# A change to a kernel

A Trainium2 kernel in raw Bass. Each change is traced through the code before it is run; then its result is given, and at the end why.

## The inputs

From the reference program:

~~~python
D_MODEL = 1024
BATCH = 1
SEQ = 256
DEPTH = 2
N_EVEN = (DEPTH + 1) // 2
N_ODD = DEPTH // 2
MIX_WIDTH = D_MODEL
HEAD_DIM = 64
GMLP_GROUPS = 4
GMLP_CHUNK = 128
GMLP_DIM = MIX_WIDTH // 2 // GMLP_GROUPS
GMLP_WIDTH = GMLP_GROUPS * GMLP_DIM
MOBA_HEADS = (MIX_WIDTH // 2) // HEAD_DIM
MOBA_WIDTH = MOBA_HEADS * HEAD_DIM
MOBA_BLOCK = 256
MOBA_TOPK = 3
MOBA_Q_BLOCK = 64
ROPE_THETA = 500000.0
ROPE_DIM = HEAD_DIM // 4
SB_HEADS = MIX_WIDTH // HEAD_DIM
SB_Q_BLOCK = 128
PEER_HEADS = 8
PEER_NKEYS = 128
PEER_NEXPERTS = PEER_NKEYS * PEER_NKEYS
PEER_DKEY = 256
PEER_TOPK = 16
PEER_TOKEN_CHUNK = 128
EVEN_IN = 2 * GMLP_WIDTH + 3 * MOBA_WIDTH
ODD_IN = 3 * SB_HEADS * HEAD_DIM
EPS = 1e-6
kernel_name = "hybrid_gmlp_moba_stickbreak_peer"
_drawn_inputs = setup_inputs
def setup_inputs(seed: int = 0) -> dict:
    key = jax.random.key(seed)
    ks = jax.random.split(key, 20)
    nrm = jax.random.normal
    f32 = jnp.float32
    D = D_MODEL
    return {
        "x": nrm(ks[0], (BATCH, SEQ, D), f32),
        "c": nrm(ks[1], (BATCH, D), f32),
        "w_mod": nrm(ks[2], (DEPTH, D, 6 * D), f32) * (0.5 * D ** -0.5),
        "b_mod": nrm(ks[3], (DEPTH, 6 * D), f32) * 0.02,
        "norm_mix": 1.0 + 0.02 * nrm(ks[4], (DEPTH, D), f32),
        "norm_ffn": 1.0 + 0.02 * nrm(ks[5], (DEPTH, D), f32),
        "even_w_in": nrm(ks[6], (N_EVEN, D, EVEN_IN), f32) * D ** -0.5,
        "gmlp_v_gain": 1.0 + 0.02 * nrm(ks[7], (N_EVEN, GMLP_GROUPS, GMLP_DIM), f32),
        "gmlp_w_s": nrm(ks[8], (N_EVEN, GMLP_GROUPS, GMLP_CHUNK, GMLP_CHUNK), f32) * GMLP_CHUNK ** -0.5,
        "gmlp_b_s": 1.0 + 0.02 * nrm(ks[9], (N_EVEN, GMLP_GROUPS, GMLP_CHUNK), f32),
        "moba_q_gain": 1.0 + 0.02 * nrm(ks[10], (N_EVEN, HEAD_DIM), f32),
        "moba_k_gain": 1.0 + 0.02 * nrm(ks[11], (N_EVEN, HEAD_DIM), f32),
        "even_w_out": nrm(ks[12], (N_EVEN, MIX_WIDTH, D), f32) * MIX_WIDTH ** -0.5,
        "odd_w_in": nrm(ks[13], (N_ODD, D, ODD_IN), f32) * D ** -0.5,
        "odd_w_out": nrm(ks[14], (N_ODD, MIX_WIDTH, D), f32) * MIX_WIDTH ** -0.5,
        "peer_w_q": nrm(ks[15], (DEPTH, D, PEER_HEADS * PEER_DKEY), f32) * D ** -0.5,
        "peer_subkeys": nrm(ks[16], (DEPTH, PEER_HEADS, 2, PEER_NKEYS, PEER_DKEY // 2), f32) * (PEER_DKEY // 2) ** -0.5,
        "peer_u": nrm(ks[17], (DEPTH, PEER_NEXPERTS, D), f32) * D ** -0.5,
        "peer_v": nrm(ks[18], (DEPTH, PEER_NEXPERTS, D), f32),
    }
def setup_inputs(seed=0):
    import zlib
    import numpy as np
    out = dict(_drawn_inputs(seed))
    spreads = {}
    factors = {'gmlp_v_gain': 4.157, 'gmlp_b_s': 3.329, 'moba_q_gain': 5.358, 'moba_k_gain': 5.675}
    for name, (base, spread) in spreads.items():
        noise = np.random.default_rng([zlib.crc32(name.encode()), seed]).standard_normal(out[name].shape)
        drawn = base * np.exp(spread * noise) if base else spread * noise
        out[name] = __import__('jax').numpy.asarray(drawn.astype(out[name].dtype))
    for name, factor in factors.items():
        out[name] = (out[name] * factor).astype(out[name].dtype)
    return out
~~~

## The kernel

This version passes the check below. Parts that the changes do not touch are left out, as marked.

~~~python
from contextlib import ExitStack
import numpy as np
import concourse.bass as bass
from concourse import mybir
D, T, P = 1024, 256, 128
C = D // P
TT = T // P
HEADS, TOPK, NKEYS = 8, 16, 128
SLOTS = HEADS * TOPK
MODC = 6 * C
HALF = NKEYS // 2
GROUP = 4
EVEN_T, ODD_T, OUT_T, WQ_T = 20, 24, 8, 16
GM = 4
# ... lines 15 to 18 left out
RAW, PAIRS = 4, MODC // 2
class Count:
    def __init__(self):
        self.n = 0
    def add(self, k=1):
        self.n += k
        return self.n
class Body:
    def __init__(self, eng, sem):
        self.eng, self.sem, self.n = eng, sem, 0
    def seq(self, ins):
# ... lines 30 to 37 stand in the diff
class Tile:
    def __init__(self, first, dyn=0):
        self.st, self.dyn = first, dyn
        self.slot, self.pair = first % RAW, first % 2
    def count(self, k=0):
        return self.st + k + self.dyn
# ... lines 44 to 47 left out
def program(nc, A, O):
# ... lines 49 to 51 left out
    with ctx:
        def sb(name, shape, dt=f32):
            return ctx.enter_context(nc.sbuf_tensor(name, shape, dt))
        def sem(name):
            return ctx.enter_context(nc.semaphore(name))
        arena = sb("arena", [P, NKEYS * T])
        raw = sb("raw", [P, RAW, D])
        whi, wlo = sb("whi", [P, 2, D], f32r), sb("wlo", [P, 2, D], f32r)
        mhi, mlo = sb("mhi", [P, C, T], f32r), sb("mlo", [P, C, T], f32r)
# ... lines 61 to 73 stand in the diff
        modt = sb("modt", [P, MODC])
        modt8 = sb("modt8", [P, 8])
        gainA = sb("gainA", [P, C])
        small = sb("small", [P, 64])
        def carve(at):
            place = [at]
            def take(*shape, dt=f32):
                n = int(np.prod(shape))
# ... lines 82 to 86 left out
                if len(shape) == 2:
                    v = v.rearrange("p (a b) -> p a b", a=shape[0])
                elif len(shape) == 3:
                    v = v.rearrange("p (a b c) -> p a b c", a=shape[0], b=shape[1])
                elif len(shape) == 4:
                    v = v.rearrange("p (a b c d) -> p a b c d", a=shape[0], b=shape[1], c=shape[2])
                return v
# ... lines 94 to 103 stand in the diff
        vt, sd = high(T), high(T)
        qk_raw, qk, vbuf = high(2, 2, T), high(2, 2, T), high(2, TT, P)
        sqqk, rstd, qn, rot = high(2, T), high(2, T), high(2, T), high(2, T)
# ... lines 107 to 112 stand in the diff
        scores = carve(AFTER_NORM)[0](HEADS, TT, 2, P)
        qT = carve(AFTER_NORM + 4096)[0](2 * HEADS, T)
        high, at_high = carve(AFTER_NORM + 4096)
        cur, cur2 = high(TT, 2, P), high(TT, 2, P)
        v16, i16 = high(TT, 2, TOPK), high(TT, 2, TOPK, dt=u32)
        cand, cand2 = high(TT, TOPK, TOPK), high(TT, TOPK, TOPK)
        best, pos = high(TT, TOPK), high(TT, TOPK, dt=u32)
        posA, posB = high(TT, TOPK, dt=u32), high(TT, TOPK, dt=u32)
# ... lines 121 to 125 left out
        bank = [ctx.enter_context(nc.psum_tensor(f"bank{b}", [P, 512], f32)) for b in range(8)]
        def stream_bank(t):
            return bank[4 + t.slot][:, 0:T]
        const_in, mix_in, subk_in = sem("const_in"), sem("mix_in"), sem("subk_in")
        raw_in = [sem(f"raw_in{s}") for s in range(RAW)]
        mod_in = [sem(f"mod_in{s}") for s in range(4)]
        mod_used = sem("mod_used")
        hi_done, lo_done, tile_done = sem("hi_done"), sem("lo_done"), sem("tile_done")
        act_evac = sem("act_evac")
        ghi_done, glo_done = sem("ghi_done"), sem("glo_done")
# ... lines 136 to 142 stand in the diff
        qsq, qss, qvar, qsd, qn_ready, qrot, qk_ready = (sem(n) for n in (
            "qsq", "qss", "qvar", "qsd", "qn_ready", "qrot", "qk_ready"))
        z_ready, s_sub, s_exp, p_ready, pT_ready, a_ready, yp_ready, y_ready = (sem(n) for n in (
            "z_ready", "s_sub", "s_exp", "p_ready", "pT_ready", "a_ready", "yp_ready", "y_ready"))
        z_ln, sp_ready, cum_ready = sem("z_ln"), sem("sp_ready"), sem("cum_ready")
        sc_ready, sc_used, best_ready, bexp, gates_ready, routeT, route_ready = (sem(n) for n in (
            "sc_ready", "sc_used", "best_ready", "bexp", "gates_ready", "routeT", "route_ready"))
        y_copied, yT_ready, out_done = sem("y_copied"), sem("yT_ready"), sem("out_done")
# ... lines 151 to 164 left out
        def _(sp):
            def load(t, src):
                if t.has(RAW):
                    sp.wait_ge(lo_done, t.count(1 - RAW))
                sp.dma_start(raw[:, t.slot, :], src).then_inc(raw_in[t.slot], 16)
            def load_all(src, first, count, body=RAW):
                with sp.Fori(0, count // body) as i:
                    for s in range(body):
                        load(Tile(first + s, i * body), src[i * body + s])
# ... lines 174 to 180 stand in the diff
                for s in range(RAW):
                    load(Tile(b["proj"] + s), proj[s])
                if l:
                    sp.wait_ge(x_ready, 16)
                mix = [(maskKQ, "maskKQ"), (negU, "negU"), (negones, "negones")] if l else [
                    (vg.rearrange("p a b -> p (a b)"), "v_gain"), (bs.rearrange("p a b -> p (a b)"), "b_s"),
                    (wsT, "wsT"), (gmask, "gmask"), (blk64, "blk64"), (rotM, "rotM"), (ropeC, "ropeC"),
                    (ropeS, "ropeS"), (maskQK, "maskQK"), (small[:, 0:2], "qk_gain")]
                for dst, name in mix:
                    src = A[name].broadcast_to([P, GM * P]) if name in ("v_gain", "b_s") else A[name]
                    sp.dma_start(dst, src).then_inc(mix_in, 16)
                sp.dma_start(subk, A["subkeys"][l]).then_inc(subk_in, 16)
# ... lines 193 to 198 left out
            sp.wait_ge(x_ready, 32)
            sp.dma_start(O["y"], xT[:, :, :]).then_inc(out_done, 16)
            sp.wait_ge(out_done, 16)
        MIX0, MIX1 = 16 * 10, 16 * 13
        @block.gpsimd
        def _(pool):
            body = Body(pool, pool_own)
            def load_mod(l, q, dyn=0):
                total = l * PAIRS + q
                if total >= 4 or not isinstance(dyn, int):
                    pool.wait_ge(mod_used, 2 * (total - 3 + dyn))
# ... lines 210 to 215 stand in the diff
            for l in range(LAYERS):
                pool.wait_ge(route_ready, l + 1)
                def onehots(g, dyn):
                    total = l * 128 + g
                    if total >= 2 or not isinstance(dyn, int):
                        pool.wait_ge(w_done, total - 1 + dyn)
                    body.seq(pool.tensor_tensor(
                        oneI[:, total % 2, :, :], iota[:, :].unsqueeze(1).broadcast_to([P, GROUP, NKEYS]),
                        slotI16[:, GROUP * (g % 4):GROUP * (g % 4) + GROUP].unsqueeze(2).broadcast_to(
                            [P, GROUP, NKEYS]), ALU.subtract))
                    pool.tensor_scalar(oneI[:, total % 2, :, :], oneI[:, total % 2, :, :].bitcast(f32), 0.0, None,
                                       ALU.is_equal).then_inc(oneI_done, 1)
                def keys16(i):
                    body.seq(pool.tensor_copy(slotI16[:, :], slotI[:, bass.ds(16 * i, 16)]))
                for half in range(2):
                    keys16(0)
                    for s in range(4):
                        onehots(64 * half + s, 0)
                    body.end()
                    with pool.Fori(1, 16) as i:
                        keys16(i)
                        for s in range(4):
                            onehots(64 * half + s, 4 * i)
# ... lines 239 to 244 stand in the diff
                        for s in range(4):
                            load_mod(1, s, 4 * i)
        @block.scalar
        def _(act):
            own = Count()
            def hi(t):
                act.wait_ge(raw_in[t.slot], t.loaded())
                if t.has(2):
                    act.wait_ge(tile_done, t.count(-1))
                act.activation(whi[:, t.pair, :], raw[:, t.slot, :], ACT.Copy).then_inc(hi_done, 1)
            def evac(t, out, func=ACT.Copy, scale=1.0):
                act.wait_ge(tile_done, t.count(1))
# ... lines 257 to 259 left out
                act.activation(out, src, func, scale=scale).then_inc(act_evac, 1)
            def norm(k):
                if k == 0:
                    act.wait_ge(const_in, 16 * 7)
                else:
                    act.wait_ge(x_ready, 8 * k)
                act.activation(sq, xT[:, :, :], ACT.Square).then_inc(sq_ready, 1)
                act.wait_ge(var_ready, k + 1)
                act.activation(sd, vt, ACT.Sqrt).then_inc(sd_ready, 1)
                for half in range(2):
                    act.wait_ge(h_ready, 2 * k + half + 1)
# ... lines 271 to 277 stand in the diff
                pj = b["proj"]
                outs = []
                if l == 0:
                    outs += [(gv[:, :, g, :], ACT.Gelu_apprx_tanh, 1.0) for g in range(GM)]
                    outs += [(uT[:, g, :], ACT.Gelu_apprx_tanh, 1.0) for g in range(GM)]
                pairs = 4 if l == 0 else 8
                for p in range(pairs):
                    q_to = qk_raw if l == 0 else qk
# ... lines 286 to 291 stand in the diff
                    if 2 <= s < len(outs) + 2:
                        k = s - 2 - first
                        if k >= 6:
                            act.wait_ge(y_ready, 4 * l + k // 3 - 1)
                        evac(Tile(pj + s - 2), *outs[s - 2])
                for s in range(first + 3):
# ... lines 298 to 301 left out
                for p in range(pairs):
                    s, e = first + 3 * p + 3, 4 * l + p + 1
                    step(s)
                    if l == 0:
# ... lines 306 to 312 left out
                        act.activation(pr, st_, ACT.Exp, scale=0.125).then_inc(s_exp, 1)
                        for h in range(2):
                            act.wait_ge(pT_ready, 2 * p + h + 1)
                            act.activation(aT[:, h, :], bank[h][:, 0:384], ACT.Copy).then_inc(a_ready, 1)
                    else:
# ... lines 318 to 322 left out
                        act.wait_ge(act_own, own.add())
                        act.activation(pr, pr, ACT.Exp, scale=-1.0).then_inc(act_own, 1)
                        act.wait_ge(act_own, own.add())
                        act.activation(pr, pr, ACT.Ln, bias=1.0).then_inc(z_ln, 1)
                        step(s + 2)
                        for h in range(2):
                            act.wait_ge(cum_ready, 2 * p + h + 1)
                            act.activation(aT[:, h, :], bank[h][:, 0:384], ACT.Exp).then_inc(a_ready, 1)
                    act.wait_ge(yp_ready, e)
                    c = (GM if l == 0 else 0) + p
                    act.activation(yT[:, c, :], bank[2][:, 0:T], ACT.Copy).then_inc(y_ready, 1)
# ... lines 334 to 336 left out
                act.activation(mhi[:, :, :], yT, ACT.Copy).then_inc(mhi_ready, 1)
# ... lines 338 to 366 left out
                act.activation(bestS, bestS, ACT.Exp).then_inc(bexp, 1)
                with act.Fori(HALF // 4, NKEYS // 4) as i:
                    for s in range(4):
                        u_step(s, 4 * i)
                for s in range(NKEYS - 2, NKEYS):
                    evac(Tile(b["u"] + s), arena[:, s * T:(s + 1) * T], ACT.Gelu_apprx_tanh)
                for half in range(2):
# ... lines 374 to 384 stand in the diff
                                   ACT.Copy).then_inc(y_copied, 1)
        @block.vector
        def _(dve):
            own = Count()
            def seq(ins):
                ins.then_inc(dve_own, 1)
                dve.wait_ge(dve_own, own.add())
            def lo(t):
                dve.wait_ge(hi_done, t.count(1))
                dve.tensor_tensor(wlo[:, t.pair, :], raw[:, t.slot, :], whi[:, t.pair, :].bitcast(f32),
                                  ALU.subtract).then_inc(lo_done, 1)
            def mod_pair(total, col, dyn=0):
                dve.wait_ge(mod_in[total % 4], 16 * (total // 4 + 1) + 4 * dyn)
# ... lines 398 to 404 stand in the diff
            def norm(l, w):
                k = 2 * l + w
                sh, sc = 3 * C * w, 3 * C * w + C
                seq(dve.scalar_tensor_tensor(gainA[:, :], modv[:, l, sc:sc + C], 1.0, norms[:, l, w, :], ALU.add,
                                             ALU.mult))
                dve.wait_ge(ss_ready, k + 1)
                dve.tensor_scalar(vt, bank[2][:, 0:T], 1.0 / D, EPS, ALU.mult, ALU.add).then_inc(var_ready, 1)
# ... lines 412 to 419 left out
                for half in range(2):
                    cs = slice(4 * half, 4 * half + 4)
                    dve.wait_ge(mhi_ready, 5 * l + 3 * w + half + 1)
                    dve.tensor_tensor(mlo[:, cs, :], hf[:, cs, :], mhi[:, cs, :].bitcast(f32),
                                      ALU.subtract).then_inc(m_ready, 1)
# ... lines 425 to 431 stand in the diff
            mod_add(0, 0, 2 * C, modt)
            for l in range(LAYERS):
                b = base[l]
                norm(l, 0)
# ... lines 436 to 444 left out
                if l == 0:
# ... lines 446 to 453 left out
                    dve.tensor_scalar(small[:, 8:16], small[:, 8:16], 1.0 / P, EPS, ALU.mult,
                                      ALU.add).then_inc(gvar, 1)
# ... lines 456 to 461 left out
                    dve.tensor_tensor(vn, vn, vg.unsqueeze(1).broadcast_to([P, TT, GM, P]),
                                      ALU.mult).then_inc(vn_ready, 1)
# ... lines 464 to 477 left out
                first = 8 if l == 0 else 0
                for p in range(pairs):
                    s, e = first + 3 * p + 3, 4 * l + p + 1
                    step(s)
                    if l == 0:
                        dve.wait_ge(qss, p + 1)
                        dve.tensor_scalar(sqqk, bank[3][:, :].rearrange("p (a b) -> p a b", a=2), 1.0 / HEAD, EPS,
                                          ALU.mult, ALU.add).then_inc(qvar, 1)
# ... lines 486 to 498 left out
                        dve.tensor_tensor(qk[:, p % 2, :, :], qk[:, p % 2, :, :], rot, ALU.add).then_inc(qk_ready, 1)
# ... lines 500 to 520 left out
                    else:
                        step(s + 1)
                        dve.wait_ge(z_ln, p + 1)
                        for h in range(2):
                            dve.scalar_tensor_tensor(st_[:, h, :], bank[h][:, 0:384], 0.0, pr[:, h, :], ALU.max,
                                                     ALU.add).then_inc(sp_ready, 1)
# ... lines 527 to 533 left out
                dve.tensor_tensor(mlo[:, :, :], yT, mhi[:, :, :].bitcast(f32), ALU.subtract).then_inc(m_ready, 1)
                for s in range(OUT_T + 2):
                    if s < OUT_T:
                        lo(Tile(b["out"] + s))
                    if s >= 2:
                        t, c = Tile(b["out"] + s - 2), s - 2
                        dve.wait_ge(tile_done, t.count(1))
                        dve.scalar_tensor_tensor(xT[:, c, :], stream_bank(t), modv[:, l, 2 * C + c:2 * C + c + 1],
                                                 xT[:, c, :], ALU.mult, ALU.add).then_inc(x_ready, 1)
                norm(l, 1)
                with dve.Fori(0, WQ_T // 4) as i:
                    for s in range(4):
                        lo(Tile(b["wq"] + s, 4 * i))
                body = Body(dve, dve_body)
                dve.wait_ge(sc_used, HEADS * (l + 1))
                with dve.Fori(0, HEADS) as i:
                    tiles = [Tile(b["u"] + s, 8 * i) for s in range(8)]
# ... lines 551 to 576 stand in the diff
                        shape = [P, TT, TOPK, TOPK]
                        row = iota[:, 0:TOPK].unsqueeze(1).unsqueeze(1).broadcast_to(shape)
                        body.seq(dve.tensor_tensor(eq, row, at.unsqueeze(3).broadcast_to(shape), ALU.is_equal))
                        body.seq(dve.tensor_tensor(eq, eq, i16[:, :, q, :].unsqueeze(2).broadcast_to(shape), ALU.mult))
                        body.seq(dve.tensor_reduce(key[:, :, bass.ds(i, 1), :].squeeze(2), eq, AX.X, ALU.add))
                    body.seq(dve.tensor_copy(bestS[:, :, bass.ds(i, 1), :].squeeze(2), best))
                    body.end()
# ... lines 584 to 590 left out
                dve.tensor_tensor(bestS, bestS, ssum.unsqueeze(3).broadcast_to(bshape),
                                  ALU.mult).then_inc(gates_ready, 1)
                dve.wait_ge(routeT, l + 1)
                dve.tensor_copy(route[:, 0, :], bank[2][:, T:2 * T])
                seq(dve.tensor_copy(route[:, 1, :].bitcast(f32r), bank[3][:, 0:T]))
                seq(dve.tensor_tensor(route[:, 2, :], bank[3][:, 0:T], route[:, 1, :], ALU.subtract))
# ... lines 597 to 611 stand in the diff
                    t0 = g * GROUP + GROUP * dyn
                    part = arena[:, HALF * T * half:HALF * T * (half + 1)].rearrange("p (j t) -> p t j", t=T)
# ... lines 614 to 629 stand in the diff
                            weigh(s - 1, dyn, 0)
                    body.end()
                body_b(0, 0, True)
                with dve.Fori(1, 16) as i:
                    body_b(4 * i, i, False)
                def g_lo(t, j):
                    dve.wait_ge(ghi_done, j + 1)
# ... lines 637 to 647 stand in the diff
                            dve.wait_ge(act_evac, acts[l]["u"] + NKEYS)
                            weigh(0, 0, 1)
# ... lines 650 to 656 stand in the diff
                    body_c(4 * i, i, False)
                weigh(63, 0, 1)
                def body_d(dyn):
                    for s in range(8):
                        t = Tile(b["v"] + HALF + s, dyn)
# ... lines 662 to 667 stand in the diff
                            mod_pair(PAIRS + q, modt8[:, 2 * q:2 * q + 2], 4 * i)
                        dve.wait_ge(mod_used, MODC + 8 + 8 * i)
                        body.seq(dve.tensor_copy(modt[:, bass.ds(8 * i, 8)], modt8[:, :]))
                        body.end()
                    mod_add(1, 0, MODC, modt)
                    with dve.Fori(PAIRS // 4, HALF // 8) as i:
                        body_d(8 * i)
                else:
                    with dve.Fori(0, HALF // 8) as i:
                        body_d(8 * i)
                for c in range(C):
                    if c % 2 == 0:
                        dve.wait_ge(yT_ready, 4 * l + c // 2 + 1)
                    dve.scalar_tensor_tensor(xT[:, c, :], bank[c // 2][:, T * (c % 2):T * (c % 2) + T],
                                             modv[:, l, 5 * C + c:5 * C + c + 1], xT[:, c, :], ALU.mult,
# ... lines 683 to 707 stand in the diff
                for c in range(C):
                    ins = pe.matmul(bank[2][:, 0:T], ones[:, :], sq[:, c, :], start=c == 0, stop=c == C - 1)
                ins.then_inc(ss_ready, 1)
            pe.wait_ge(const_in, 16 * 7)
            for l in range(LAYERS):
# ... lines 713 to 718 left out
                tiles = EVEN_T if l == 0 else ODD_T
                first = 8 if l == 0 else 0
# ... lines 721 to 727 left out
                for s in range(first + 3):
                    step(s)
                    if l == 0 and s == 9:
                        pe.wait_ge(vn_ready, 1)
                        for g in range(GM):
                            for a in range(TT):
                                at = T * (g % 2) + a * P
# ... lines 735 to 738 left out
                for p in range(pairs):
# ... lines 740 to 743 left out
                    if l == 0:
# ... lines 745 to 763 left out
                        for h, hd in enumerate(heads):
                            z = bank[h]
                            pe.matmul(z[:, 0:P], q[hd, 0:P], k[hd, 0:P], start=True, stop=False,
                                      skip_group_check=True)
                            pe.matmul(z[:, 0:P], ident[:, :], maskQK, start=False, stop=False,
                                      skip_group_check=True)
                            pe.matmul(z[:, P:384], q[hd, P:T], k[hd, :], start=False, stop=False,
                                      skip_group_check=True)
                            ins = pe.matmul(z[:, T:384], ident[:, :], maskQK, start=False, stop=True,
                                            skip_group_check=True)
# ... lines 774 to 781 left out
                    else:
                        pe.wait_ge(act_evac, ae + s - 1)
                        pe.wait_ge(a_ready, 2 * (e - 1))
                        for h, hd in enumerate(heads):
                            z = bank[h]
                            pe.matmul(z[:, 0:T], k[hd, 0:P], q[hd, :], start=True, stop=False,
                                      skip_group_check=True)
                            pe.matmul(z[:, 0:P], ident[:, :], maskKQ, start=False, stop=False,
                                      skip_group_check=True)
                            pe.matmul(z[:, T:384], k[hd, P:T], q[hd, P:T], start=False, stop=False,
                                      skip_group_check=True)
                            ins = pe.matmul(z[:, T:384], ident[:, :], maskKQ, start=False, stop=True,
                                            skip_group_check=True)
                        ins.then_inc(z_ready, 1)
                        step(s + 1)
                        for h in range(2):
# ... lines 798 to 800 left out
                            pe.matmul(z[:, P:T], negones, sp_[:, T:384], start=False, stop=False,
                                      skip_group_check=True)
                            pe.matmul(z[:, T:384], negU, sp_[:, T:384], start=False, stop=True,
                                      skip_group_check=True).then_inc(cum_ready, 1)
                        step(s + 2)
                    pe.wait_ge(y_ready, e - 1) if e > 1 else None
                    for h, hd in enumerate(heads):
                        pe.wait_ge(a_ready, 2 * (e - 1) + h + 1)
                        yo = bank[2]
                        pe.matmul(yo[hd, 0:T], v[:, 0, hd], aT[:, h, 0:T], start=True, stop=False,
                                  skip_group_check=True)
                        ins = pe.matmul(yo[hd, P:T], v[:, 1, hd], aT[:, h, T:384], start=False, stop=True,
                                        skip_group_check=True)
# ... lines 814 to 821 left out
                def ring(name, s, dyn):
                    pe.wait_ge(act_evac, acts[l][name] + s - 3 + dyn)
                    weights(Tile(b[name] + s, dyn))
# ... lines 825 to 842 left out
                for a in range(TT):
                    for src, at in ((keyI, 0), (keyJ, T)):
                        pe.transpose(bank[2][:, at + a * P:at + (a + 1) * P],
                                     src[:, a, :, :].rearrange("p a b -> p (a b)"), ident[:, :])
                pe.wait_ge(gates_ready, l + 1)
                for a in range(TT):
# ... lines 849 to 892 stand in the diff
                for s in range(4):
                    ins = v_tile(NKEYS - 4 + s, 0, False, s == 3)
                for c in range(C):
                    for a in range(TT):
# ... lines 897 to 901 left out
                        at = T * (c % 2) + a * P
# ... lines 903 to 928 left out
def kernel(**inputs):
# ... lines 930 to 933 left out
    def tiles(w):
# ... lines 935 to 959 left out
    A = {n: nc.dram_tensor(f"in_{n}", a.shape, mybir.dt.float32, kind="ExternalInput").ap() for n, a in data.items()}
# ... lines 961 to 965 left out
~~~

## The check

Each version is built for the chip and then run in the instruction-level simulator with its race detector on. The run must end, and the outputs must be finite and agree with the reference within bounds. A version can fail by a data race, a semaphore race, a deadlock, NaN or inf, wrong values, a read of memory that it has not written, or a refusal by the build. The simulator fills memory that was never written with NaN and refuses most reads of bytes that still belong to an earlier tile.

## Change 1, to the kernel above

~~~diff
--- before.py
+++ after.py
@@ -30,8 +30,11 @@
         self.n += 1
         ins.then_inc(self.sem, 1)
         self.wait()
-    def wait(self):
-        self.eng.wait_ge(self.sem, self.n)
+    def go(self, ins):
+        self.n += 1
+        ins.then_inc(self.sem, 1)
+    def wait(self, back=0):
+        self.eng.wait_ge(self.sem, self.n - back)
     def end(self):
         self.eng.sem_clear(self.sem)
         self.n = 0
@@ -61,13 +64,12 @@
         xT = sb("xT", [P, C, T])
         ghi, glo = sb("ghi", [P, 2, T], f32r), sb("glo", [P, 2, T], f32r)
         oneI = sb("oneI", [P, 2, GROUP, NKEYS], f32r)
-        gJhi, gJlo = sb("gJhi", [P, 2, GROUP, HALF], f32r), sb("gJlo", [P, 2, GROUP, HALF], f32r)
+        gJhi, gJlo = sb("gJhi", [P, 2, 2 * GROUP, HALF], f32r), sb("gJlo", [P, 2, 2 * GROUP, HALF], f32r)
         slotI = sb("slotI", [P, T])
         route = sb("route", [P, 3, T])
         slotI16 = sb("slotI16", [P, 16])
-        route16 = sb("route16", [P, 3, 16])
         ident, ones, iota = sb("ident", [P, P]), sb("ones", [P, P]), sb("iota", [P, P])
-        cact = sb("cact", [P, D])
+        kept_c = nc.dram_tensor("kept_c", (1, D), f32, kind="Internal").ap()
         modv = sb("modv", [P, LAYERS, MODC])
         bmod = sb("bmod", [P, LAYERS, MODC])
         norms = sb("norms", [P, LAYERS, 2, C])
@@ -94,10 +96,10 @@
             return take, place
         low, _ = carve(0)
         modw = low(4, 2, D)
-        junk = low(D)
+        junk, cact = low(D), low(D)
         yT = low(C, T)
         uT, gv, vn = low(GM, T), low(TT, GM, P), low(TT, GM, P)
-        wsT, bs, vg = low(GM, P), low(GM, P), low(GM, P)
+        vg = low(GM, P)
         high, at_high = carve(NKEYS * T // 2)
         hf, sq = high(C, T), high(C, T)
         gsq = carve(NKEYS * T // 2)[0](TT * GM, P)
@@ -107,6 +109,7 @@
         st_, pr, aT = high(2, 384), high(2, 384), high(2, 384)
         blk64, rotM, ropeC, ropeS = high(P), high(P), high(T), high(T)
         negU, negones, maskKQ, maskQK, gmask = high(P), high(P), high(P), high(P), high(P)
+        wsT, bs = high(GM, P), high(GM, P)
         assert at_high[0] <= 30720
         subk = carve(30720)[0](2 * HEADS, P)
         AFTER_NORM = NKEYS * T // 2 + 2 * C * T + 2 * T
@@ -136,7 +139,7 @@
         oneI_done, gJ_done, w_done, w_used = sem("oneI_done"), sem("gJ_done"), sem("w_done"), sem("w_used")
         dve_own, act_own, pool_own = sem("dve_own"), sem("act_own"), sem("pool_own")
         dve_body = sem("dve_body")
-        exp_c = sem("exp_c")
+        exp_c, c_ready, c_kept, c_back = sem("exp_c"), sem("c_ready"), sem("c_kept"), sem("c_back")
         sq_ready, ss_ready, var_ready, sd_ready = sem("sq_ready"), sem("ss_ready"), sem("var_ready"), sem("sd_ready")
         h_ready, mhi_ready, m_ready, x_ready = sem("h_ready"), sem("mhi_ready"), sem("m_ready"), sem("x_ready")
         gvar, gsd, vn_ready, mixed, ya_ready = (sem(n) for n in ("gvar", "gsd", "vn_ready", "mixed", "ya_ready"))
@@ -174,7 +177,7 @@
             for dst, name in ((xT[:, :, :], "xT"), (norms[:, :, :, :], "norms"), (bmod[:, :, :], "bmod"),
                               (ident[:, :], "ident"), (ones[:, :], "ones"), (iota[:, :], "iota")):
                 sp.dma_start(dst, A[name]).then_inc(const_in, 16)
-            sp.dma_start(cact[:, :], A["c"].broadcast_to([P, D])).then_inc(const_in, 16)
+            sp.dma_start(cact, A["c"].broadcast_to([P, D])).then_inc(const_in, 16)
             for l in range(LAYERS):
                 b = base[l]
                 proj, out = SRC[l]["proj"], SRC[l]["out"]
@@ -210,6 +213,8 @@
                 pool.dma_start(modw[:, total % 4, :, :], A["w_mod"][l, q + dyn]).then_inc(mod_in[total % 4], 16)
             for q in range(4):
                 load_mod(0, q)
+            pool.wait_ge(c_ready, 1)
+            pool.dma_start(kept_c, cact[0:1, :]).then_inc(c_kept, 16)
             with pool.Fori(1, PAIRS // 4) as i:
                 for s in range(4):
                     load_mod(0, s, 4 * i)
@@ -239,6 +244,8 @@
                         body.end()
                 if l == 0:
                     pool.wait_ge(tile_done, base[0]["v"] + HALF)
+                    pool.wait_ge(c_kept, 16)
+                    pool.dma_start(cact, kept_c.broadcast_to([P, D])).then_inc(c_back, 16)
                     for q in range(4):
                         load_mod(1, q)
                     with pool.Fori(1, PAIRS // 4) as i:
@@ -271,7 +278,7 @@
                     act.activation(mhi[:, 4 * half:4 * half + 4, :], hf[:, 4 * half:4 * half + 4, :],
                                    ACT.Copy).then_inc(mhi_ready, 1)
             act.wait_ge(const_in, 16 * 7)
-            act.activation(junk, cact[:, :], ACT.Exp, scale=-1.0).then_inc(exp_c, 1)
+            act.activation(junk, cact, ACT.Exp, scale=-1.0).then_inc(exp_c, 1)
             for l in range(LAYERS):
                 b = base[l]
                 norm(2 * l)
@@ -286,6 +293,8 @@
                     outs += [(q_to[:, p % 2, 0, :], ACT.Copy, 0.125 if l else 1.0), (q_to[:, p % 2, 1, :], ACT.Copy, 1.0),
                              (vbuf[:, p % 2, :, :], ACT.Copy, 1.0)]
                 first = len(outs) - 3 * pairs
+                if l:
+                    act.preload_act_table_set("natural_log_exp_and_others")
                 def step(s):
                     if s < len(outs):
                         hi(Tile(pj + s))
@@ -374,11 +383,12 @@
                     with act.Fori(half * HALF // 4, (half + 1) * HALF // 4) as i:
                         for s in range(4):
                             t = Tile(b["v"] + s, 4 * i)
-                            hi(t)
                             if s == 0:
                                 act.wait_ge(w_used, 128 * l + 64 * (half + 1))
+                            act.wait_ge(tile_done, t.count(-1))
                             act.activation(ghi[:, t.pair, :], arena[:, bass.ds(s * T + i * (4 * T), T)],
                                            ACT.Copy).then_inc(ghi_done, 1)
+                            hi(t)
                 act.wait_ge(tile_done, b["v"] + NKEYS)
                 for k in range(4):
                     act.activation(ysb[:, k // 2, 512 * (k % 2):512 * (k % 2) + 512], bank[4 + k][:, :],
@@ -398,7 +408,7 @@
                 for r in range(2):
                     if total or r:
                         dve.wait_ge(mod_used, 2 * (total + dyn) + r)
-                    dve.scalar_tensor_tensor(junk, modw[:, total % 4, r, :], 1.0, cact[:, :], ALU.mult, ALU.mult,
+                    dve.scalar_tensor_tensor(junk, modw[:, total % 4, r, :], 1.0, cact, ALU.mult, ALU.mult,
                                              accum_out=col[:, r:r + 1]).then_inc(mod_used, 1)
             def mod_add(l, a, b_, src):
                 seq(dve.tensor_tensor(modv[:, l, a:b_], src[:, a:b_], bmod[:, l, a:b_], ALU.add))
@@ -425,7 +435,8 @@
             dve.wait_ge(exp_c, 1)
             seq(dve.tensor_scalar(junk, junk, 1.0, None, ALU.add))
             seq(dve.reciprocal(junk, junk))
-            seq(dve.tensor_tensor(cact[:, :], cact[:, :], junk, ALU.mult))
+            dve.tensor_tensor(cact, cact, junk, ALU.mult).then_inc(c_ready, 1)
+            dve.wait_ge(c_ready, 1)
             for q in range(8):
                 mod_pair(q, modt[:, 2 * q:2 * q + 2])
             dve.wait_ge(mod_used, 16)
@@ -551,26 +562,35 @@
                     lo(tiles[0])
                     lo(tiles[1])
                     body.seq(dve.tensor_copy(cur, scores[:, bass.ds(i, 1), :, :, :].squeeze(1)))
-                    for a in range(TT):
-                        for q in range(2):
-                            c1, c2, top, idx = cur[:, a, q, :], cur2[:, a, q, :], v16[:, a, q, :], i16[:, a, q, :]
-                            body.seq(dve.max(top[:, 0:8], c1))
+                    def top16(lists, between):
+                        n = len(lists)
+                        for c1, c2, top, idx in lists:
+                            body.go(dve.max(top[:, 0:8], c1))
+                        for c1, c2, top, idx in lists:
+                            body.wait(n - 1)
+                            body.go(dve.match_replace(c2, top[:, 0:8], c1, -3e38))
+                        between(0)
+                        for c1, c2, top, idx in lists:
                             dve.max_index(idx[:, 0:8], top[:, 0:8], c1)
-                            body.seq(dve.match_replace(c2, top[:, 0:8], c1, -3e38))
-                            body.seq(dve.max(top[:, 8:16], c2))
-                            body.seq(dve.max_index(idx[:, 8:16], top[:, 8:16], c2))
-                            lo(tiles[2 + (2 * a + q)])
+                        for c1, c2, top, idx in lists:
+                            body.wait(n - 1)
+                            body.go(dve.max(top[:, 8:16], c2))
+                        between(1)
+                        for c1, c2, top, idx in lists:
+                            body.wait(n - 1)
+                            body.go(dve.max_index(idx[:, 8:16], top[:, 8:16], c2))
+                    def between(first):
+                        return lambda k: (lo(tiles[first + 2 * k]), lo(tiles[first + 2 * k + 1]))
+                    top16([(cur[:, a, q, :], cur2[:, a, q, :], v16[:, a, q, :], i16[:, a, q, :])
+                           for a in range(TT) for q in range(2)], between(2))
+                    body.wait()
                     body.seq(dve.tensor_tensor(cand, v16[:, :, 0, :].unsqueeze(3).broadcast_to([P, TT, TOPK, TOPK]),
-                                          v16[:, :, 1, :].unsqueeze(2).broadcast_to([P, TT, TOPK, TOPK]), ALU.add))
-                    for a in range(TT):
-                        c1 = cand[:, a, :, :].rearrange("p a b -> p (a b)")
-                        c2 = cand2[:, a, :, :].rearrange("p a b -> p (a b)")
-                        body.seq(dve.max(best[:, a, 0:8], c1))
-                        dve.max_index(pos[:, a, 0:8], best[:, a, 0:8], c1)
-                        body.seq(dve.match_replace(c2, best[:, a, 0:8], c1, -3e38))
-                        body.seq(dve.max(best[:, a, 8:16], c2))
-                        body.seq(dve.max_index(pos[:, a, 8:16], best[:, a, 8:16], c2))
-                        lo(tiles[6 + a])
+                                               v16[:, :, 1, :].unsqueeze(2).broadcast_to([P, TT, TOPK, TOPK]),
+                                               ALU.add))
+                    top16([(cand[:, a, :, :].rearrange("p a b -> p (a b)"),
+                            cand2[:, a, :, :].rearrange("p a b -> p (a b)"), best[:, a, :], pos[:, a, :])
+                           for a in range(TT)], lambda k: lo(tiles[6 + k]))
+                    body.wait()
                     dve.tensor_scalar(posA, pos, 4, None, ALU.logical_shift_right)
                     body.seq(dve.tensor_scalar(posB, pos, TOPK - 1, None, ALU.bitwise_and))
                     for q, (at, key) in enumerate(((posA, keyI), (posB, keyJ))):
@@ -597,15 +617,18 @@
                 dve.tensor_copy(slotI[:, :], bank[2][:, 0:T]).then_inc(route_ready, 1)
                 def gated(g, dyn, half):
                     total = l * 128 + 64 * half + g
-                    if total >= 2 or not isinstance(dyn, int):
-                        dve.wait_ge(w_done, total - 1 + dyn)
-                    row = iota[:, HALF * half:HALF * half + HALF]
-                    for k in range(GROUP):
-                        col = 4 * (g % 4) + k
-                        for part, dst in ((1, gJhi), (2, gJlo)):
-                            ins = dve.tensor_scalar(dst[:, total % 2, k, :], row, route16[:, 0, col:col + 1],
-                                                    route16[:, part, col:col + 1], ALU.is_equal, ALU.mult)
-                    ins.then_inc(gJ_done, 1)
+                    two = (total // 2) % 2
+                    if total >= 4 or not isinstance(dyn, int):
+                        dve.wait_ge(w_done, total - 2 + dyn)
+                    shape = [P, 2 * GROUP, HALF]
+                    def spread(k):
+                        return route[:, k, bass.ds(g * GROUP + GROUP * dyn, 2 * GROUP)].unsqueeze(2).broadcast_to(
+                            shape)
+                    high_, low_ = gJhi[:, two, :, :], gJlo[:, two, :, :]
+                    row = iota[:, HALF * half:HALF * half + HALF].unsqueeze(1).broadcast_to(shape)
+                    body.seq(dve.tensor_tensor(high_, row, spread(0), ALU.is_equal))
+                    body.seq(dve.tensor_tensor(low_, high_.bitcast(f32), spread(2), ALU.mult))
+                    dve.tensor_tensor(high_, high_.bitcast(f32), spread(1), ALU.mult).then_inc(gJ_done, 1)
                 def weigh(g, dyn, half):
                     total = l * 128 + 64 * half + g
                     dve.wait_ge(w_done, total + 1 + dyn)
@@ -614,16 +637,11 @@
                     part = part[:, bass.ds(t0, GROUP), :]
                     w = bank[total % 2][:, 0:GROUP * HALF].rearrange("p (t j) -> p t j", t=GROUP)
                     dve.tensor_tensor(part, w, part, ALU.mult).then_inc(w_used, 1)
-                def route_columns(s, dyn16):
-                    if s == 0:
-                        body.seq(dve.tensor_copy(route16[:, :, :], route[:, :, bass.ds(dyn16, 16)]))
                 def body_b(dyn, i, first):
-                    if l or not first:
-                        dve.wait_ge(gJ_done, 128 * l + dyn)
                     for s in range(4):
                         lo(Tile(b["u"] + HALF + s, dyn))
-                        route_columns(s, 16 * i)
-                        gated(s, dyn, 0)
+                        if s % 2 == 0:
+                            gated(s, dyn, 0)
                         if first and s == 1:
                             dve.wait_ge(act_evac, acts[l]["u"] + HALF)
                         if not (first and s == 0):
@@ -637,11 +655,9 @@
                     dve.tensor_tensor(glo[:, t.pair, :], arena[:, bass.ds((j - 128 * l) * T, T)],
                                       ghi[:, t.pair, :].bitcast(f32), ALU.subtract).then_inc(glo_done, 1)
                 def body_c(dyn, i, first):
-                    dve.wait_ge(gJ_done, 128 * l + HALF + dyn)
                     for s in range(4):
                         t = Tile(b["v"] + s, dyn)
                         lo(t)
-                        route_columns(s, 16 * i)
                         if first and s == 0:
                             weigh(63, 0, 0)
                         elif first and s == 1:
@@ -650,7 +666,8 @@
                         else:
                             weigh(s - 1, dyn, 1)
                         g_lo(t, 128 * l + s + dyn)
-                        gated(s, dyn, 1)
+                        if s % 2 == 0:
+                            gated(s, dyn, 1)
                     body.end()
                 body_c(0, 0, True)
                 with dve.Fori(1, 16) as i:
@@ -662,6 +679,7 @@
                         lo(t)
                         g_lo(t, 128 * l + HALF + s + dyn)
                 if l == 0:
+                    dve.wait_ge(c_back, 16)
                     with dve.Fori(0, PAIRS // 4) as i:
                         body_d(8 * i)
                         for q in range(4):
@@ -683,25 +701,28 @@
                                              ALU.add).then_inc(x_ready, 1)
         @block.tensor
         def _(pe):
-            def three(out, wh, wl, mh, ml, start=True, stop=True, swap=False):
-                for k, (w, m) in enumerate(((wh, mh), (wh, ml), (wl, mh))):
-                    ins = pe.matmul(out, w, m, start=start and k == 0, stop=stop and k == 2, skip_group_check=True)
-                return ins
             def weights(t, swap=False):
-                pe.wait_ge(lo_done, t.count(1))
                 out = stream_bank(t)
+                pe.wait_ge(hi_done, t.count(1))
                 if swap:
                     for a in range(TT):
+                        ms, o = slice(a * P, (a + 1) * P), out[:, a * P:(a + 1) * P]
+                        if a == 0:
+                            pe.wait_ge(lo_done, t.count(1))
                         for c in range(C):
-                            ws = slice(c * P, (c + 1) * P)
-                            ms = slice(a * P, (a + 1) * P)
-                            ins = three(out[:, a * P:(a + 1) * P], mhi[:, c, ms], mlo[:, c, ms],
-                                        whi[:, t.pair, ws], wlo[:, t.pair, ws], c == 0, c == C - 1)
+                            w = slice(c * P, (c + 1) * P)
+                            pe.matmul(o, mhi[:, c, ms], whi[:, t.pair, w], start=c == 0, stop=False)
+                            pe.matmul(o, mhi[:, c, ms], wlo[:, t.pair, w], start=False, stop=False)
+                            ins = pe.matmul(o, mlo[:, c, ms], whi[:, t.pair, w], start=False, stop=c == C - 1)
                 else:
                     for c in range(C):
-                        ws = slice(c * P, (c + 1) * P)
-                        ins = three(out, whi[:, t.pair, ws], wlo[:, t.pair, ws], mhi[:, c, :], mlo[:, c, :],
-                                    c == 0, c == C - 1)
+                        w = whi[:, t.pair, c * P:(c + 1) * P]
+                        pe.matmul(out, w, mhi[:, c, :], start=c == 0, stop=False)
+                        pe.matmul(out, w, mlo[:, c, :], start=False, stop=False)
+                    pe.wait_ge(lo_done, t.count(1))
+                    for c in range(C):
+                        ins = pe.matmul(out, wlo[:, t.pair, c * P:(c + 1) * P], mhi[:, c, :], start=False,
+                                        stop=c == C - 1)
                 ins.then_inc(tile_done, 1)
             def norm(k):
                 pe.wait_ge(sq_ready, k + 1)
@@ -849,44 +870,55 @@
                     ins = pe.transpose(bank[3][:, a * P:(a + 1) * P], bestS[:, a, :, :].rearrange("p a b -> p (a b)"),
                                        ident[:, :])
                 ins.then_inc(routeT, 1)
-                def onehot_product(g, dyn, half):
+                def onehot_product(g, dyn, half, half_dyn=0):
                     total = l * 128 + 64 * half + g
                     pe.wait_ge(oneI_done, total + 1 + dyn)
-                    pe.wait_ge(gJ_done, total + 1 + dyn)
+                    if g % 2 == 0:
+                        pe.wait_ge(gJ_done, total // 2 + 1 + half_dyn)
                     if total >= 2 or not isinstance(dyn, int):
                         pe.wait_ge(w_used, total - 1 + dyn)
                     for k in range(GROUP):
                         out = bank[total % 2][:, HALF * k:HALF * (k + 1)]
-                        pe.matmul(out, oneI[:, total % 2, k, :], gJhi[:, total % 2, k, :], start=True, stop=False)
-                        ins = pe.matmul(out, oneI[:, total % 2, k, :], gJlo[:, total % 2, k, :], start=False,
-                                        stop=True)
+                        two, at = (total // 2) % 2, GROUP * (total % 2) + k
+                        pe.matmul(out, oneI[:, total % 2, k, :], gJhi[:, two, at, :], start=True, stop=False)
+                        ins = pe.matmul(out, oneI[:, total % 2, k, :], gJlo[:, two, at, :], start=False, stop=True)
                     ins.then_inc(w_done, 1)
-                def body_b(dyn):
-                    for s in range(4):
-                        ring("u", HALF + s, dyn)
-                        onehot_product(s, dyn, 0)
+                def body_b(i):
+                    for s in range(4):
+                        ring("u", HALF + s, 4 * i)
+                        onehot_product(s, 4 * i, 0, 2 * i)
                 body_b(0)
                 with pe.Fori(1, 16) as i:
-                    body_b(4 * i)
+                    body_b(i)
                 def v_tile(s, dyn, start=False, stop=False):
                     t = Tile(b["v"] + s, dyn)
-                    pe.wait_ge(lo_done, t.count(1))
+                    vs = [slice(512 * h, 512 * h + 512) for h in range(2)]
+                    ts_ = [slice(a * P, (a + 1) * P) for a in range(TT)]
+                    pe.wait_ge(hi_done, t.count(1))
+                    pe.wait_ge(ghi_done, 128 * l + s + 1 + dyn)
+                    for a in range(TT):
+                        for h in range(2):
+                            pe.matmul(bank[4 + 2 * a + h][:, :], ghi[:, t.pair, ts_[a]], whi[:, t.pair, vs[h]],
+                                      start=start, stop=False, skip_group_check=True)
                     pe.wait_ge(glo_done, 128 * l + s + 1 + dyn)
                     for a in range(TT):
-                        ts_ = slice(a * P, (a + 1) * P)
-                        for h in range(2):
-                            vs = slice(512 * h, 512 * h + 512)
-                            ins = three(bank[4 + 2 * a + h][:, :], ghi[:, t.pair, ts_], glo[:, t.pair, ts_],
-                                        whi[:, t.pair, vs], wlo[:, t.pair, vs], start, stop)
+                        for h in range(2):
+                            pe.matmul(bank[4 + 2 * a + h][:, :], glo[:, t.pair, ts_[a]], whi[:, t.pair, vs[h]],
+                                      start=False, stop=False, skip_group_check=True)
+                    pe.wait_ge(lo_done, t.count(1))
+                    for a in range(TT):
+                        for h in range(2):
+                            ins = pe.matmul(bank[4 + 2 * a + h][:, :], ghi[:, t.pair, ts_[a]],
+                                            wlo[:, t.pair, vs[h]], start=False, stop=stop, skip_group_check=True)
                     return ins.then_inc(tile_done, 1)
-                def body_c(dyn, start):
-                    for s in range(4):
-                        v_tile(s, dyn, start and s == 0)
-                        onehot_product(s, dyn, 1)
+                def body_c(i, start):
+                    for s in range(4):
+                        v_tile(s, 4 * i, start and s == 0)
+                        onehot_product(s, 4 * i, 1, 2 * i)
                 pe.wait_ge(act_evac, acts[l]["u"] + NKEYS)
                 body_c(0, True)
                 with pe.Fori(1, 16) as i:
-                    body_c(4 * i, False)
+                    body_c(i, False)
                 with pe.Fori(16, 31) as i:
                     for s in range(4):
                         v_tile(s, 4 * i)
~~~

### Trace

1. The hunks in order.
 - `Body`: adds `go` and `wait(back)`, on `dve_body`.
 - Buffers: `gJhi`/`gJlo` double, `route16` goes, `cact` leaves its own tensor, DRAM `kept_c` appears.
 - Carves: `cact` goes into low arena; `wsT`, `bs` move to the high carve.
 - Semaphores: `c_ready`, `c_kept`, `c_back`.
 - SP, ACT and DVE name `cact` without `[:, :]`.
 - Pool: saves `cact` to `kept_c` and restores it mid layer 0.
 - ACT: an Exp/Ln table preload for l=1; in the v loop `hi(t)` moves behind the `w_used` wait and the `ghi` copy.
 - DVE: `top16` interleaves the lists; `gated` builds two groups at once; `route_columns` and two `gJ_done` waits leave; a `c_back` wait arrives.
 - PE: `weights`, `v_tile` split their waits; `onehot_product` counts `gJ_done` per pair.

2. Space. Each gJ tensor grows from 2·4·64·4 = 2048 to 4096 bytes per partition, together +4096. `cact` returns 4096 and `route16` 192, so the net is −192. The low carve is 8192+1024+1024+2048+3072+512 = 15872 words, below 16384. The high carve reaches 29312 after `gmask`, then +1024 = 30336, which passes `assert at_high[0] <= 30720`.

3. Moved names. `wsT`, `bs` now span words 29312 to 30336. SP's mix list writes them in layer 0 under the same names; the u evacuation reuses that region only after the mix. `subk` begins at 30720, so no byte is shared.

4. `top16` with n=4. Four `go` make the count 4; `body.wait(3)` waits for 1, the first `max`. After the first replace n=5 and the next wait is for 2. The third pass begins at n=8 and waits for 5, the first replace; the fourth begins at 12 and waits for 9, the first second-half `max`. Each consumer waits for its own producer. With n=2 the back is 1 and the same holds. The following `body.wait()` takes the full count before `cand` or `posA` reads.

5. `gated`. For g=0, dyn=4, l=0: `two`=0 and the wait is `w_done` ≥ 2, so products 0 and 1, the earlier readers of that half, are over. For g=2, dyn=4 it is ≥ 4. The product for g=1 reads `at` = 4+k of pair 0. PE's `gJ_done` is `total // 2 + 1 + half_dyn`: 1, 2, then 3 at i=1, one increment per pair. The three tensor ops chain by `body.seq`. This matches.

6. `cact` save and restore. DVE's `c_ready` precedes pool's copy; pool waits `c_kept` before the restore, and `tile_done` ≥ v+64 frees arena tiles 36 to 39; DVE waits `c_back`. One question: what keeps the save's read ahead of ACT's u evacuation into tiles 36 to 39? Nothing on ACT or DVE waits on `c_kept`; pool alone does, late. Yet later `load_mod` transfers in the same queue span 128 partitions, and DVE consumes them before the u phase, as their `modw` lies in arena words that phase overwrites. The Trainium skill's page on DMA says that on one queue of one engine a later descriptor's completion implies earlier ones have finished reading. So the bytes are probably safe, but by no direct semaphore; whether a race detector credits it stays open.

7. ACT's v loop, layer 0, i=0, s=0, half=0. The new order is:
 `act.wait_ge(w_used, 128 * l + 64 * (half + 1))`, so 64;
 `act.wait_ge(tile_done, t.count(-1))`;
 the `ghi` copy;
 `hi(t)`, which increments `hi_done` for tile v+0.
 Formerly `hi(t)` came ahead of the wait. Who brings `w_used` to 64?

8. `w_used` is incremented only in `weigh`. In `body_b` the first body skips s=0 and calls `weigh(s - 1, ...)` for s=1..3: groups 0, 1, 2. The trip i=1 gives groups 3 to 6. The last trip, i=15, dyn=60, gives 59 to 62. So `body_b` leaves `w_used` at 63.

9. Group 63 is weighed in `body_c(0, 0, True)`, whose s=0 reads `t = Tile(b["v"] + s, dyn)`, `lo(t)`, then `if first and s == 0: weigh(63, 0, 0)`. `lo(t)` begins with `dve.wait_ge(hi_done, t.count(1))`, which is b["v"]+1. ACT converts tiles one at a time in ring order, one `hi_done` each, and v+0 is converted only in this loop; after the u tiles the count is b["v"]. DVE therefore stops one short of its wait.

10. Can anything break the cycle? ACT waits for `w_used` 64; only DVE's `weigh(63, 0, 0)` supplies it, queued behind `lo(v+0)`; that waits for ACT's `hi(v+0)`, queued behind ACT's wait. PE can finish `w_done` 64 and u tile 127, then waits in `v_tile(0)` for `hi_done` too. SP only fills `raw`; pool has no part in `hi_done` or `w_used`. The lines omitted in ACT's u loop could matter only if they converted v+0 ahead, which would convert it twice. The cycle has two engines and no timing in it.

11. Is half=1 alike? There `weigh(63, 0, 1)` stands before `body_d`'s first `lo`, so 128 is reached without `hi(v+64)`. The stop is at half 0 only, and layer 0 never gets past it.

12. Remaining places. In `weights` without swap, the hi products wait for `hi_done` and the `wlo` pass for `lo_done`; the first matmul has start and the rest accumulate, in one bank. In swap form, a=1's start clears the bits of a finished group, which loses nothing. `v_tile` starts each of banks 4 to 7 once. The Trainium skill does not say whether the preload call takes a set name; its string is a set that page names.

13. Weighing. The hang at the entry to the first v tile of layer 0 follows on every schedule. The save of `cact` against the u evacuation comes earlier in the program but is only a possible complaint. The forecast is that ACT and DVE will stop, each waiting for the other, and the run will not end.

Verdict before the run: it deadlocks (chance of passing: 4 in 100).

### Result

The version deadlocked.

~~~text
DeadlockException: Deadlock detected!
simulate(): machine quiescent with 16 timeline(s) still parked — deadlock:
  core 0 I-2980: parked on SemWait { wait: SyncWait { sync_type: semaphore, id: 112, ant_name: Some("hi_done"), wait_mode: sem_ge_imm, wait_value: Some(173), wait_reg: None }, receive_overhead_ns: 7 }
  core 0 I-6066: parked on SemWait { wait: SyncWait { sync_type: semaphore, id: 112, ant_name: Some("hi_done"), wait_mode: sem_ge_imm, wait_value: Some(173), wait_reg: None }, receive_overhead_ns: 12 }
  core 0 I-692: parked on SemWait { wait: SyncWait { sync_type: semaphore, id: 120, ant_name: Some("w_done"), wait_mode: sem_ge_imm, wait_value: Some(65), wait_reg: None }, receive_overhead_ns: 35 }
[cut]
~~~

## Trying a fix

Steps 7 to 10 found it: the two printed `hi_done` waits for 173 are `lo(v+0)` and `v_tile(0)`, since b["v"] is 172; the `w_done` 65 wait is pool's, downstream. ACT's entry is cut. Group 63 must be weighed before DVE asks for v+0.

~~~diff
--- before.py
+++ after.py
@@ -659,10 +659,8 @@
                         t = Tile(b["v"] + s, dyn)
                         lo(t)
-                        if first and s == 0:
-                            weigh(63, 0, 0)
-                        elif first and s == 1:
+                        if first and s == 1:
                             dve.wait_ge(act_evac, acts[l]["u"] + NKEYS)
                             weigh(0, 0, 1)
-                        else:
+                        elif not (first and s == 0):
                             weigh(s - 1, dyn, 1)
                         g_lo(t, 128 * l + s + dyn)
@@ -670,4 +668,5 @@
                             gated(s, dyn, 1)
                     body.end()
+                weigh(63, 0, 0)
                 body_c(0, 0, True)
                 with dve.Fori(1, 16) as i:
~~~

`weigh(63, 0, 0)` needs only `w_done` 64, which PE reaches before its first v tile, so `w_used` becomes 64 and ACT goes on to `hi(v+0)`. The number of `weigh` calls and their order are unchanged, and ACT keeps its new order. The risk is a fault hidden behind the hang: the `cact` restore, or wrong values. The save of `cact` rests on ring order, and the u phase ran without a printed complaint. Chance of passing: 86 in 100.

The patched version passed the check.

The run confirms that, with ACT's new order, the order of `weigh(63, 0, 0)` behind `lo(t)` was the fault, on the simulator; it was not run on a chip. The patch cures it, adds no wait and serves both layers. Half 1 needs no mending. That ring order protects the save of `cact` is not proven by this pass alone.

## Why change 1 failed

The deciding rule comes from the code: each engine's waits hold everything queued behind them, so an increment must not stand behind a wait that can be satisfied only after the wait for that same increment has passed. In the passing kernel the same DVE order was safe because `hi(t)` stood in front of ACT's `w_used` wait. The cycle holds on every schedule, so a chip would hang too.

The trace in hindsight. Steps 7 to 10 decided it. Step 4 is false in its counts: "Four `go` make the count 4; `body.wait(3)` waits for 1" leaves out the `cur` copy's `body.seq`. The count is 5 and the wait is for 2; the second replace waits for 3, not 2; the third pass begins at 9 and waits for 6, the fourth at 13 and waits for 10. Each still names its own producer.

Step 6's doubt over `kept_c` is settled for the checker alone: the patched version keeps those lines and passed. The rule that it uses holds within one ring: a later packet's write comes after an earlier packet's read. Its claim that DVE uses the later `modw` loads before the u phase rests on left-out lines.

To carry over. When an instruction that increments a semaphore is moved behind a wait on its engine, find the increment that brings the awaited counter to the exact value, and check whether anything queued ahead of that increment waits, directly or through other engines, for the moved instruction, above all where the last group of one loop is finished inside the first trip of the next.
